# A change to a kernel

A Trainium2 kernel in raw Bass. Each change is traced through the code before it is run; then its result is given, and at the end why.

## The inputs

From the reference program:

~~~python
D_MODEL = 2048
BATCH = 1
SEQ = 256
DEPTH = 1
DEC_BATCH = 8
DEC_SEQ = 1
PAST_LEN = 2048
PAGE_SIZE = 128
F32 = jnp.float32
HEAD_DIM = 128
RET_HEADS = D_MODEL // (2 * HEAD_DIM)
NSA_HEADS = D_MODEL // (2 * HEAD_DIM)
NSA_KV_HEADS = 2
RET_W = RET_HEADS * HEAD_DIM
NSA_W = NSA_HEADS * HEAD_DIM
KV_W = NSA_KV_HEADS * HEAD_DIM
MIX_W = RET_W + NSA_W
RET_CHUNK = 128
RET_ROPE_THETA = 10000.0
ROPE_THETA = 500000.0
ROT_DIM = HEAD_DIM // 4
CMP_BLOCK = 64
SEL_TOPK = 16
WINDOW = 512
WIN_Q_BLOCK = 128
SEL_Q_BLOCK = 64
N_GROUPS = 4
EXPERTS_PER_GROUP = 8
N_EXPERTS = N_GROUPS * EXPERTS_PER_GROUP
EXPERT_TOPK = 2
D_EXPERT = 512
MOE_BLOCK = 128
LN_EPS = 1e-5
GN_EPS = 1e-5
NEG = -1e30
DEEPNORM_ALPHA = (2 * DEPTH) ** 0.25
DEEPNORM_BETA = (8 * DEPTH) ** -0.25
SPLITS = (RET_W, RET_W, RET_W, RET_W, NSA_W, KV_W, KV_W, KV_W, KV_W, KV_W, KV_W, NSA_HEADS * 3)
IN_W = sum(SPLITS)
kernel_name = 'retnet_nsa_hymba_hmoe_deepnorm_step'
~~~

The reference program's inputs, by name, type and shape:

~~~text
x_prompt: float32 [1, 256, 2048]
x_sample: float32 [8, 1, 2048]
cache_cmp_k: float32 [1, 160, 128, 2, 128]
cache_cmp_v: float32 [1, 160, 128, 2, 128]
cache_sel_k: float32 [1, 160, 128, 2, 128]
cache_sel_v: float32 [1, 160, 128, 2, 128]
cache_win_k: float32 [1, 8, 512, 2, 128]
cache_win_v: float32 [1, 8, 512, 2, 128]
state_ret: float32 [1, 8, 8, 128, 128]
page_table: int32 [8, 16]
w_in: float32 [1, 2048, 6680]
w_cmp_k: float32 [1, 64, 128]
w_cmp_v: float32 [1, 64, 128]
ret_gn_g: float32 [1, 1024]
w_o: float32 [1, 2048, 2048]
ln1_g: float32 [1, 2048]
ln1_b: float32 [1, 2048]
w_group: float32 [1, 2048, 4]
b_group: float32 [1, 4]
w_expert: float32 [1, 2048, 32]
b_expert: float32 [1, 32]
w_gate: float32 [1, 32, 2048, 512]
w_up: float32 [1, 32, 2048, 512]
w_down: float32 [1, 32, 512, 2048]
ln2_g: float32 [1, 2048]
ln2_b: float32 [1, 2048]
~~~

## The kernel

This version passes the check below. Parts that the changes do not touch are left out, as marked.

~~~python
from contextlib import ExitStack
import numpy as np
import concourse.bass as bass
from concourse import mybir
F32 = mybir.dt.float32
I32 = mybir.dt.int32
ALU = mybir.AluOpType
F32R = mybir.dt.float32r
ACT = mybir.ActivationFunctionType
AX_X = mybir.AxisListType.X
P = 128
D = 2048
KT = D // P
NP_TOK, NS_TOK = 256, 8
# ... lines 15 to 24 left out
CHUNK = 512
# ... lines 26 to 31 left out
BS = 32
# ... lines 33 to 158 left out
SLOT = 4 * CHUNK
# ... lines 160 to 181 left out
    arena, ps, ft, cst = m.arena, m.ps, m.xt, m.cst
# ... lines 183 to 218 left out
    S = {n: sem(n) for n in names.split()}
# ... lines 220 to 792 left out
def phase_s(nc, block, a, o, m, sem):
    arena, ps, xt, ident, tr = m.arena, m.ps, m.xt, m.cst[:, 0:P], m.s_t
# ... lines 795 to 804 left out
    prob, probw, prob_c = w(2, CHUNK + 4), w(2, P + 4), w(256)
# ... lines 806 to 816 left out
    keys_t = w(2, 5, CHUNK)
# ... lines 818 to 829 left out
    S = {n: sem(n) for n in names.split()}
# ... lines 831 to 961 left out
    def _(v):
# ... lines 963 to 980 left out
        def peaks(h):
            v.wait_ge(S["s_scored"], 8 * h + 8)
            v.scalar_tensor_tensor(prob[:, h, 0:CHUNK].rearrange("p (j k) -> p j k", j=4), ps[:, h, :].rearrange("p (j k) -> p j k", j=4),
# ... lines 984 to 1027 left out
        v.memset(prob[:, :, CHUNK:CHUNK + 4], NEG)
# ... lines 1029 to 1036 left out
        for h in (0, 1):
            v.scalar_tensor_tensor(prob[0:32, h, CHUNK:CHUNK + 4], ps[0:32, 3, 256 + 8 * h:260 + 8 * h], SCALE, s_("mine", 32)[:, 0:4], ALU.mult, ALU.add)
# ... lines 1039 to 1095 left out
    def _(pe):
# ... lines 1097 to 1133 left out
        def turn_probs(h):
# ... lines 1135 to 1138 left out
            pe.transpose(ps[0:4, 3, 128:160], prob[0:32, h, CHUNK:CHUNK + 4], ident[0:32, 0:32])
# ... lines 1140 to 1210 left out
                for h in (0, 1):
                    last = pe.matmul(ps[:, 3, 336 + 33 * h:369 + 33 * h], s_("to_half", 16)[:, h * P:(h + 1) * P], selrow[0:16, :],
                                     start=True, stop=True)
                last.then_inc(S["s_selb"], 1)
            if i == 10:
                turn_peaks(0)
            if i == 11:
                turn_back(0)
            if i == 12:
                totals(0)
            if i == 14:
                turn_probs(0)
        retained(range(0, 6))
        turn_peaks(1)
        values(0)
        turn_back(1)
        values(1)
        totals(1)
        values(2)
        turn_probs(1)
        values(3)
        values(4)
        fold(0)
        values(5)
        retained(range(6, NS_TOK)).then_inc(S["s_or"], 1)
        fold(1)
        values(6)
        pe.wait_ge(S["s_gated"], 1)
        pe.transpose(ps[:, 2, 256:320], o_n[0:64, :], id64).then_inc(S["s_ft"], 1)
        values(7)
        fold(2)
        fold(3).then_inc(S["s_ot"], 1)
def project_in(sp, a, m, n):
    slot = PLACE[n]
    sp.dma_start(view(m.arena, slot * SLOT, KT, P), a["w_o"].rearrange("(k p) n -> p k n", p=P)[:, :, n * P:(n + 1) * P]
                 ).then_inc(m.full[slot], 16)
def phase_m(nc, a, o, m, sem):
    arena, ps, xt = m.arena, m.ps, m.xt
    _, _, (cr, CR) = constants()
    r_ = lambda n, r=P: m.cr[0:r, CR[n][0]:CR[n][0] + CR[n][1]]
    ident = r_("ident")
    ring = view(arena, 0, NSLOT, SLOT)
    h = view(arena, H0, 3, D)
    ht = view(arena, LN0, KT, T)
    sums_y = view(arena, LN0, 2, D)
    w_r = view(arena, WR0, KT, NG + NE)
    n_lg = NG + NE
    lasting = Taker(arena, XT0 - 68, XT0)
    agg, rstd, shift, gb_x = lasting(3, 2), lasting(3), lasting(3), lasting(2, KT)
    code, ov_code, gate_w = lasting(2, 3), lasting(2, 3), lasting(2, 3)
    code_g = lasting(2, 3)
    late = Taker(arena, WR0, XT0 - 452)
    acc_s, ln_rows, same = late(CHUNK), late(2, CHUNK), late(P)
    fin, s_stat, s_mv, s_dev, s_nmean, s_rstd, same_32 = late(2, 4, 6), late(6), late(2), late(1), late(1), late(1), late(BS)
    sm, top = Taker(arena, TMP0, XT0 - 452), Taker(arena, XT0 - 452, XT0 - 68)
    stats = sm(3, KT, 6)
    gb_r, cols = sm(2, KT), sm(2, n_lg)
    spread, lg_t = top(2, n_lg), top(T)
    gb_in = sm(P)
    bias, lg = sm(n_lg), sm(3, n_lg)
    w_beta = view(arena, sm.at, KT, n_lg)
    gm, gs, tm, goh, pg = sm(3), sm(3), sm(3), sm(3, NG), sm(3, NG)
    el, sel = sm(3, NG, EPG), sm(3, EPG)
    em, es, m1, m2 = sm(3), sm(3), sm(3), sm(3)
    oh = [sm(3, EPG), sm(3, EPG)]
    e12 = [sm(3, NG, EPG), sm(3, NG, EPG)]
    both, sums = sm(3, NE), sm(2, NE)
    keys, above, wide, place = sm(NE), sm(NE), sm(NE), sm(NE)
    nb, scan = sm(NE), sm(2, NE)
    rank, ovb, more = sm(2, 3), sm(2, 3), sm(2, 3)
    over_f, order_f = sm(NOVER + 1), sm(NE - N_FIRST)
    hold = Taker(arena, XT0 - 452, XT0 - 68)
    hb, hs = hold(2 * P), hold(2, 2, BS)
    big = Taker(arena, XT0, END)
    xg, xs = big(4, P), big(KT, BS)
    pick, pick_w, pick_1 = big(3, P), big(3, P), big(3, P)
    ye = big(D)
    versus, stepped = view(ye, 0, NE, NE), view(ye, 0, len(STEPS), NE)
    ge, listed = view(ye, 0, NOVER, NE), view(ye, NOVER * NE, NE - N_FIRST, NE)
    at_block, in_block, prod = view(ye, 1536, 3, NE), view(ye, 1632, 3, NE), view(ye, 1728, 2, 3, NE)
    sel_t = m.sel_t
    names = (
        "c_in c_x0 c_x1 c_x2 c_x3 c_gbt c_gw c_cols c_spread c_hp c_tr c_stats c_rows_in c_lt c_lt_in c_mv c_std c_h c_lg c_gx c_sub c_exp c_e c_cum c_order c_idx "
        "used d_sel d_gath d_xg d_xt d_xm d_xs d_gu d_sil d_hb d_ht d_hs d_dn d_ye d_turn d_turned d_comb d_add d_ln d_spread d_ln_free "
        "d_pair d_paired o_code o_eq o_sel o_gath o_xg o_xt o_xm o_xs o_sil o_hb o_ht o_hs o_ye o_turn o_turned o_comb o_add o_used "
        "f_ln f_lnq f_y f_comb f_add f_total f_less f_sq f_std f_rs f_smv f_mean f_dev f_var f_sstd f_sub f_o f_so f_st ")
    S = {n: sem(n) for n in names.split()}
    full = m.full
    wg = a["w_gate"].rearrange("e (p k) f -> e p k f", p=P)
    wu = a["w_up"].rearrange("e (p k) f -> e p k f", p=P)
    wd = a["w_down"].rearrange("e (u p j) f -> e u p j f", p=P, j=2)
    n_wo = 16
    final_first = n_wo + 12 * (NE - 1)
    def chunk_slot(e, j):
        return PLACE[(n_wo + 12 * e + j) % NSLOT]
    n_pairs = 6 * NE
    def in_two(u):
        return chunk_slot(u // 6, u % 6 * 2) == NSLOT - 1
    def pair_landed(e, i):
        u = 6 * e + i
        return m.pair_full[u % N_PAIRS], 16 * sum(2 if in_two(v) else 1 for v in range(u % N_PAIRS, u + 1, N_PAIRS))
    def down_landed(e, f):
        if e == NE - 1 and f >= 2:
            return [(m.final_full[f - 2], 16)]
        return [] if f % 2 else [pair_landed(e, 4 + f // 2)]
    def over_pair(j):
        return (("gate", "up")[j // 2 % 2], j // 4 * 2 + j % 2) if j < 8 else ("down", j - 8)
    n_static = n_wo + 12 * NE
    last_use = {PLACE[c % NSLOT]: c for c in range(n_static)}
    by_use = sorted(range(NSLOT), key=lambda s: last_use[s])
    own, spare = by_use[0:5], by_use[5:]
    assert all(last_use[s] < final_first for s in own)
    ln2, squares, centred = [ring[:, s] for s in own[0:2]], ring[:, own[3]], ring[:, own[4]]
    ends = Taker(arena, own[2] * SLOT, (own[2] + 1) * SLOT)
    yq, sel_q = [ends(CHUNK), ends(CHUNK)], [ends(T_WIDE), ends(T_WIDE)]
    shares, total, less, spread_of = ends(2, 8), ends(2, 4), ends(2), ends(2)
    def over_slot(c):
        s = spare[c % len(spare)]
        fills = (s in PLACE[0:n_wo]) + 1 + c // len(spare)
        free = (S["used"], last_use[s] + 1) if c < len(spare) else (S["o_used"], c - len(spare) + 1)
        return s, 16 * fills, free
    position = POSITION
    ends_position = [b + 1 == NB or position[b + 1] != position[b] for b in range(NB)]
    held = [b for b in range(NB) if not ends_position[b]]
    n_units = 9
    final = NB - 1
    assert NB % 4 == 2 and ends_position[final] and ends_position[final - 1]
    def hidden_done(b):
        if b in held:
            return S["d_gu"], held.index(b) + 1
        return S["used"], n_wo + 12 * position[b] + 8
    def down_done(b):
        if b in held:
            return S["d_dn"], held.index(b) + 1
        return S["used"], n_wo + 12 * position[b] + 12
    h_by_k = [h[0:n, t].rearrange("p (k q) -> p k q", k=KT) for t, (_, n) in enumerate(TOK)]
    in_order = lambda t, n: h[0:n, t].rearrange("p (k q) -> p q k", k=KT)
    with nc.Block() as block:
        def extra(eng):
            eng.wait_ge(S["c_idx"], 1)
            return eng.value_load(m.over[0:1, NOVER:NOVER + 1], min_val=0, max_val=NOVER)
        @block.sync
        def _(sp):
            def one_weight(s, eid, j, landed):
                what, i = over_pair(j)
                if what == "down":
                    sp.dma_start(ring[:, s], wd[eid, i // 2, :, i % 2, :]).then_inc(landed, 16)
                else:
                    src = (wg if what == "gate" else wu)[eid, :, 4 * i:4 * i + 4, :]
                    sp.dma_start(ring[:, s].rearrange("p (k f) -> p k f", k=4), src).then_inc(landed, 16)
            def weight_pair(s, eid, i, landed):
                both = view(arena, s * SLOT, 2 * SLOT)
                if i >= 4:
                    sp.dma_start(both.rearrange("p (j f) -> p j f", j=2), wd[eid, i - 4]).then_inc(landed, 16)
                else:
                    src = (wg, wu)[i % 2][eid, :, i // 2 * 8:i // 2 * 8 + 8, :]
                    sp.dma_start(both.rearrange("p (k f) -> p k f", k=8), src).then_inc(landed, 16)
            for c in range(N_EARLY, n_wo):
                project_in(sp, a, m, c)
            for e in range(NE):
                eid = e
                if e == N_FIRST:
                    sp.wait_ge(S["c_order"], 1)
                if e >= N_FIRST:
                    eid = sp.value_load(m.order[0:1, e - N_FIRST:e - N_FIRST + 1], min_val=0, max_val=NE - 1)
                for i in range(6):
                    c, landed = n_wo + 12 * e + 2 * i, pair_landed(e, i)[0]
                    if 6 * e + i == n_pairs - 1:
                        for j in (0, 1):
                            sp.wait_ge(S["used"], c + j - NSLOT + 1)
                            one_weight(chunk_slot(e, 2 * i + j), eid, 2 * i + j, m.final_full[j])
                    elif in_two(6 * e + i):
                        for j in (0, 1):
                            sp.wait_ge(S["used"], c + j - NSLOT + 1)
                            one_weight(chunk_slot(e, 2 * i + j), eid, 2 * i + j, landed)
                    else:
                        sp.wait_ge(S["used"], c + 1 - NSLOT + 1)
                        weight_pair(chunk_slot(e, 2 * i), eid, i, landed)
            for k, name in enumerate(("ln2_g", "ln2_b")):
                sp.wait_ge(S["used"], last_use[own[k]] + 1)
                sp.dma_start(ln2[k], a[name].broadcast_to([P, D])).then_inc(S["f_ln"], 16)
            n_over = extra(sp)
            def over(i):
                with sp.If(n_over > i):
                    eid = sp.value_load(m.over[0:1, i:i + 1], min_val=0, max_val=NE - 1)
                    for j in range(12):
                        s, _, free = over_slot(12 * i + j)
                        sp.wait_ge(*free)
                        one_weight(s, eid, j, full[s])
                    if i + 1 < NOVER:
                        over(i + 1)
            over(0)
            for half in (0, 1):
                sp.wait_ge(S["f_o"], half + 1)
                cols = slice(half * D // 2, (half + 1) * D // 2)
                sp.dma_start(o["y_p"][0, 0:P, cols], sums_y[:, 0, cols]).then_inc(S["f_st"], 16)
            sp.wait_ge(S["f_so"], 1)
            for c in range(4):
                sp.dma_start(o["y_s"].rearrange("a b d -> (a b) d")[:, c * CHUNK:(c + 1) * CHUNK], acc_s[BS * c:BS * c + NS_TOK, :]
                             ).then_inc(S["f_st"], 16)
            sp.wait_ge(S["f_st"], 16 * 8)
        @block.gpsimd
        def _(pool):
            pool.wait_ge(S["d_ln_free"], 1)
            for j, name in enumerate(("ln1_g", "ln1_b")):
                for c in range(4):
                    pool.dma_start(ln_rows[BS * c:BS * c + 1, j, :], a[name][:, c * CHUNK:(c + 1) * CHUNK]).then_inc(S["d_ln"], 16)
# ... lines 1418 to 1424 stand in the diff
            A = nc.scalar
            for part in range(4):
                act.dma_start(ht[:, 4 * part:4 * part + 4, :],
                              a["x_t"].rearrange("p (k t) -> p k t", k=KT)[:, 4 * part:4 * part + 4, :]).then_inc(S[f"c_x{part}"], 16)
                if part == 0:
                    act.dma_start(m.cr, a["const_r"]).then_inc(S["c_in"], 16)
                    act.dma_start(w_r, a["w_r"].rearrange("p (k n) -> p k n", k=KT)).then_inc(S["c_in"], 16)
                    for j, name in enumerate(("ln1_g", "ln1_b")):
                        act.dma_start(gb_in[KT * j:KT * j + KT, :], a[name].rearrange("a (k p) -> (a k) p", p=P)).then_inc(S["c_in"], 16)
                        act.dma_start(gb_x[:, j, :], a[name].rearrange("a (p k) -> p (a k)", p=P)).then_inc(S["c_in"], 16)
                    act.dma_start(bias, a["b_r"].broadcast_to([P, n_lg])).then_inc(S["c_in"], 16)
            for n in range(KT):
                act.wait_ge(S["c_tr"], n + 1)
                if n == KT - 1:
                    act.wait_ge(S["c_lt"], 1)
                    A.copy(lg_t[0:n_lg, :], ps[0:n_lg, 4, 0:T]).then_inc(S["c_lt_in"], 1)
                    act.wait_ge(S["c_stats"], 1)
                eight = slice(n * P // KT, (n + 1) * P // KT)
                for t in (0, 1):
                    A.copy(in_order(t, P)[:, eight, :], ps[:, 2 + n % 2, t * P:(t + 1) * P].rearrange("p (q k) -> p q k", k=KT))
                A.copy(in_order(2, NS_TOK)[:, eight, :], ps[0:NS_TOK, 2 + n % 2, 2 * P:3 * P].rearrange("p (q k) -> p q k", k=KT)).then_inc(S["c_rows_in"], 1)
            act.wait_ge(S["c_mv"], 1)
            A.activation(rstd, agg[:, :, 1], ACT.Sqrt, bias=r_("eps")).then_inc(S["c_std"], 1)
            act.wait_ge(S["c_h"], 1)
            for t, (t0, n) in enumerate(TOK):
                A.activation(h[0:n, t], h[0:n, t], ACT.Identity, bias=shift[0:n, t:t + 1], scale=rstd[0:n, t:t + 1]).then_inc(S["c_h"], 1)
                if t == 0:
                    act.wait_ge(S["c_gx"], 1)
                    A.activation(pg, pg, ACT.Exp).then_inc(S["c_exp"], 1)
            act.wait_ge(S["c_sub"], 1)
            A.activation(m1, m1, ACT.Exp).then_inc(S["c_exp"], 1)
            def gathered(b):
                act.wait_ge(S["d_gath"], b + 1)
                A.copy(xg.rearrange("p k q -> p (k q)"), ps[:, 2, :]).then_inc(S["d_xg"], 1)
            def hidden(b):
                act.wait_ge(*hidden_done(b))
                A.activation(hb[64:P, :], ps[0:64, 0, 0:2 * P], ACT.Silu).then_inc(S["d_sil"], 1)
            def hidden_turned(b):
                act.wait_ge(S["d_ht"], b + 1)
                A.copy(hs.rearrange("p c u s -> p (c u s)"), ps[:, 1, 0:4 * BS]).then_inc(S["d_hs"], 1)
            def gates_turned(n, first, rows):
                act.wait_ge(S["d_turn"], n + 1)
                A.copy(sel_t[first:first + rows, 0:T], ps[0:rows, 5, 0:T]).then_inc(S["d_turned"], 1)
            def outputs(b, first):
                act.wait_ge(*down_done(b))
                for n in range(4):
                    last = A.copy(ye[first:first + BS, n * CHUNK:(n + 1) * CHUNK], ps[BS * n:BS * n + BS, 4, :])
                last.then_inc(S["d_ye"], 1)
            def over(i):
                with act.If(n_over > i):
                    act.wait_ge(S["o_gath"], i + 1)
                    A.copy(xg.rearrange("p k q -> p (k q)"), ps[:, 2, :]).then_inc(S["o_xg"], 1)
                    act.wait_ge(S["o_turn"], i + 1)
                    A.copy(sel_t[64:96, 0:T], ps[0:BS, 5, 0:T]).then_inc(S["o_turned"], 1)
                    act.wait_ge(S["o_used"], 12 * i + 8)
                    A.activation(hb[64:P, :], ps[0:64, 0, 0:2 * P], ACT.Silu).then_inc(S["o_sil"], 1)
                    act.wait_ge(S["o_ht"], i + 1)
                    A.copy(hs.rearrange("p c u s -> p (c u s)"), ps[:, 1, 0:4 * BS]).then_inc(S["o_hs"], 1)
                    act.wait_ge(S["o_used"], 12 * i + 12)
                    for n in range(4):
                        last = A.copy(ye[64:96, n * CHUNK:(n + 1) * CHUNK], ps[BS * n:BS * n + BS, 4, :])
                    last.then_inc(S["o_ye"], 1)
                    if i + 1 < NOVER:
                        over(i + 1)
            gathered(0)
            for b in range(NB):
                if b == HOIST:
                    n_over = extra(act)
                if b == final:
                    act.wait_ge(S["d_turn"], N_GROUP)
                    A.copy(sel_q[0][:, 0:T], ps[:, 5, 0:T])
                    A.copy(sel_q[1][:, 0:T], ps[:, 6, 0:T]).then_inc(S["d_turned"], 1)
                hidden(b)
                if b + 1 < NB:
                    gathered(b + 1)
                hidden_turned(b)
                if b % 4 == 1 and b < final:
                    gates_turned(b // 4, 0, P)
                if b == 0:
                    act.wait_ge(S["c_idx"], 1)
                if b < final - 1:
                    outputs(b, BS * (b % 4))
                elif b < final:
                    act.wait_ge(*down_done(b))
                    A.copy(yq[0], ps[:, 4, :]).then_inc(S["d_ye"], 1)
# ... lines 1510 to 1513 left out
            def totals(t):
                for c in range(4):
                    chunk = slice(c * CHUNK, (c + 1) * CHUNK)
# ... lines 1517 to 1541 left out
        def _(v):
# ... lines 1543 to 1562 left out
            for n in range(KT):
# ... lines 1564 to 1567 left out
                v.wait_ge(S["used"], n + 1)
# ... lines 1569 to 1647 left out
            v.tensor_tensor(pick_f, pick_wf, pick_1f, ALU.add).then_inc(S["d_sel"], 1)
# ... lines 1649 to 1657 left out
            def select(of, first, at, n, over=None):
# ... lines 1659 to 1678 left out
                last.then_inc(S["d_sel" if over is None else "o_sel"], 1)
# ... lines 1680 to 1685 left out
            def turned(b):
                v.wait_ge(S["d_xt"], b + 1)
                v.tensor_tensor(xs_4, turned_rows, per_row[0], ALU.mult).then_inc(S["d_xm"], 1)
                v.wait_ge(S["d_xm"], b + 1)
                v.tensor_tensor(xs_4, xs_4, per_row[1], ALU.add).then_inc(S["d_xs"], 1)
            def hidden(b):
                v.wait_ge(S["d_sil"], b + 1)
                v.tensor_tensor(hb[64:P, :], hb[64:P, :], ps[64:P, 0, 0:2 * P], ALU.mult).then_inc(S["d_hb"], 1)
            def add_unit(u):
                if u < 8:
                    out = sums_y[:, u // 4, u % 4 * CHUNK:(u % 4 + 1) * CHUNK]
# ... lines 1697 to 1699 left out
            def add_outputs(n):
                for u in range(n_units):
                    v.wait_ge(S["d_comb"], n_units * n + u + 1)
                    add_unit(u).then_inc(S["d_add"], 1)
            def own_added():
                for t in (0, 1):
                    v.wait_ge(S["d_pair"], t + 1)
                    for c in range(4):
                        out = sums_y[:, t, c * CHUNK:(c + 1) * CHUNK]
# ... lines 1709 to 1711 left out
            def residual(c):
                chunk = slice(c * CHUNK, (c + 1) * CHUNK)
                v.wait_ge(S["d_spread"], c + 1)
                for t, (_, n) in enumerate(TOK):
                    R = slice(0, n) if t < 2 else slice(BS * c, BS * c + n)
                    out = sums_y[R, t, chunk] if t < 2 else acc_s[R]
                    some = in_order(t, n)[:, c * CHUNK // KT:(c + 1) * CHUNK // KT, :]
# ... lines 1719 to 1721 left out
                last.then_inc(S["d_ln_free"], 1)
# ... lines 1723 to 1773 left out
            v.sem_inc(S["d_ln_free"], 1)
# ... lines 1775 to 1794 left out
            for b in range(NB):
# ... lines 1796 to 1799 left out
                if b == final:
                    v.wait_ge(S["d_ye"], final)
# ... lines 1802 to 1809 left out
                if b % 4 == 2 and b // 4 + 1 < N_GROUP:
                    v.wait_ge(S["d_turn"], b // 4 + 1)
# ... lines 1812 to 1829 left out
            for c in range(4):
                chunk = slice(c * CHUNK, (c + 1) * CHUNK)
# ... lines 1832 to 1842 left out
            done.link(v.scalar_tensor_tensor(acc_s, acc_s, s_nmean, ln_rows[:, 0, :], ALU.add, ALU.mult))
            v.scalar_tensor_tensor(acc_s, acc_s, s_rstd, ln_rows[:, 1, :], ALU.mult, ALU.add).then_inc(S["f_so"], 1)
            normed(1)
        @block.tensor
        def _(pe):
            def spare_products(count):
                for _ in range(count):
                    pe.matmul(ps[:, 7, :], ident, m.cr[:, 0:CHUNK], start=True, stop=True)
# ... lines 1851 to 1869 left out
            for n in range(KT):
# ... lines 1871 to 1883 left out
                last.then_inc(S["used"], 1)
# ... lines 1885 to 1916 left out
            def hidden(slots, landed, release, freed, between=None):
                for i in range(4):
# ... lines 1919 to 1923 left out
                    for kk in range(4):
                        k = 4 * i + kk
                        for q in range(4):
                            s, at = slots[first + 2 * (q // 2)], kk * CHUNK + q % 2 * (CHUNK // 2)
                            last = pe.matmul(ps[BS * q:BS * q + BS, 0, 0:CHUNK // 2], xs[:, kk * 4 + i, :], ring[:, s, at:at + CHUNK // 2],
# ... lines 1929 to 1938 left out
            def down(slots, landed, release, freed):
                for f in range(4):
                    for full_sem, filled in landed[f]:
                        pe.wait_ge(full_sem, filled)
                    for n in range(4):
                        last = pe.matmul(ps[BS * n:BS * n + BS, 4, :], hs[:, f % 2, f // 2, :], ring[:, slots[f], n * CHUNK:(n + 1) * CHUNK],
# ... lines 1945 to 1948 left out
            def unit(u, rows, bank):
                if u < 8:
                    t0, n = TOK[u // 4]
                    return pe.matmul(ps[:, bank, :], sel_t[rows, t0:t0 + n], ye[rows, u % 4 * CHUNK:(u % 4 + 1) * CHUNK], start=True, stop=True)
                for c in range(4):
                    last = pe.matmul(ps[BS * c:BS * c + BS, bank, :], sel_t[rows, 2 * P:T_WIDE], ye[rows, c * CHUNK:(c + 1) * CHUNK],
                                     start=True, stop=True)
                return last
            def combine(n, n_ye, n_turned, rows):
                pe.wait_ge(S["d_ye"], n_ye)
                pe.wait_ge(S["d_turned"], n_turned)
                if n == 0:
                    pe.wait_ge(S["d_ln_free"], 5)
                for u in range(n_units):
                    if n_units * n + u >= 3:
                        pe.wait_ge(S["d_add"], n_units * n + u - 2)
                    unit(u, rows, 5 + u % 3).then_inc(S["d_comb"], 1)
            def spread(c):
                pe.wait_ge(S["d_ln"], 128)
                if c:
                    pe.wait_ge(S["d_ln_free"], c + 1)
                row = slice(BS * c, BS * c + 1)
                for j in (0, 1):
                    last = pe.matmul(ps[:, 6 + j, :], r_("ones")[row, :], ln_rows[row, j, :], start=True, stop=True)
                last.then_inc(S["d_spread"], 1)
# ... lines 1974 to 1982 left out
            def own_sums(i):
                if i < 3:
                    pe.wait_ge(S["d_ye"], final)
                    pe.wait_ge(S["d_turned"], N_GROUP)
# ... lines 1987 to 2023 left out
            pe.wait_ge(S["d_sel"], 1)
            pe.wait_ge(S["c_h"], 4)
            gather(0).then_inc(S["d_gath"], 1)
            pe.wait_ge(S["d_xg"], 1)
            turn().then_inc(S["d_xt"], 1)
            for b in range(NB):
# ... lines 2030 to 2034 left out
                if b == final:
                    pe.wait_ge(S["d_add"], n_units * (N_GROUP - 1))
                    repeat_gates(0, 5)
                    repeat_gates(BS, 6).then_inc(S["d_turn"], 1)
                pe.wait_ge(S["d_xs"], b + 1)
                if b:
                    pe.wait_ge(S["d_hb"], b)
                last = hidden(slots[0:8], [landed[0:2], [], landed[2:4], []], release, S["used"],
                              own_sums if b == final else
                              (lambda i: combine(b // 4 - 1, b, b // 4, slice(0, P)) if i == 2 else None) if b % 4 == 0 and b else None)
                if not release:
                    last.then_inc(S["d_gu"], 1)
                if b + 1 < NB:
                    if (b + 1) % 4 == 0:
                        pe.wait_ge(S["d_sel"], (b + 1) // 4 + 2)
                    if b + 1 == N_FIRST:
                        pe.wait_ge(S["d_sel"], 2)
                    gather(BS * ((b + 1) % 4)).then_inc(S["d_gath"], 1)
                pe.wait_ge(S["d_hb"], b + 1)
                turn_hidden().then_inc(S["d_ht"], 1)
                if b + 1 < NB:
                    pe.wait_ge(S["d_xg"], b + 2)
                    turn().then_inc(S["d_xt"], 1)
                if b % 4 == 1 and b < final:
                    if b > 4:
                        pe.wait_ge(S["d_add"], n_units * (b // 4))
                    turn_gates(0, P).then_inc(S["d_turn"], 1)
                pe.wait_ge(S["d_hs"], b + 1)
                if b:
                    pe.wait_ge(S["d_ye"], b)
                last = down(slots[8:12], [down_landed(position[b], f) for f in range(4)], release, S["used"])
                if not release:
                    last.then_inc(S["d_dn"], 1)
                if b < 4:
                    spread(b)
            def last_sums():
                pe.wait_ge(S["f_y"], 1)
                def second_sum(c):
                    pe.matmul(ps[:, SUM_BANK + c, :], ident, sums_y[:, 1, c * CHUNK:(c + 1) * CHUNK], start=True, stop=False)
# ... lines 2074 to 2098 left out
        m.arena = ctx.enter_context(nc.sbuf_tensor("arena", [P, END], F32))
# ... lines 2100 to 2175 left out
~~~

## The check

Each version is built for the chip and then run in the instruction-level simulator with its race detector on. The run must end, and the outputs must be finite and agree with the reference within bounds. A version can fail by a data race, a semaphore race, a deadlock, NaN or inf, wrong values, a read of memory that it has not written, or a refusal by the build. The simulator fills memory that was never written with NaN and refuses most reads of bytes that still belong to an earlier tile.

## Change 1, to the kernel above

~~~diff
--- before.py
+++ after.py
@@ -1418,7 +1418,7 @@
             pool.wait_ge(S["d_ln_free"], 5)
             for j, name in enumerate(("ln2_g", "ln2_b")):
                 for c in range(4):
-                    pool.dma_start(ln_rows[BS * c:BS * c + BS, j, :], a[name][:, c * CHUNK:(c + 1) * CHUNK].broadcast_to([BS, CHUNK])
+                    pool.dma_start(ln_rows[BS * c:BS * c + NS_TOK, j, :], a[name][:, c * CHUNK:(c + 1) * CHUNK].broadcast_to([NS_TOK, CHUNK])
                                    ).then_inc(S["f_lnq"], 16)
         @block.scalar
         def _(act):
~~~

### Trace

1. The diff has one hunk, in the gpsimd queue after `pool.wait_ge(S["d_ln_free"], 5)`. The DMA that fills `ln_rows` with ln2_g and ln2_b now writes rows `BS*c` to `BS*c + NS_TOK` (8 rows) in place of `BS*c` to `BS*c + BS` (32 rows). The source broadcast shrinks from `[BS, CHUNK]` to `[NS_TOK, CHUNK]`. The semaphore `f_lnq` still gets 16 per DMA, 8 DMAs, 128 in all.

2. Shapes and legality. `ln_rows = late(2, CHUNK)` is [128, 2, 512]. The destination `ln_rows[BS*c:BS*c+8, j, :]` is [8, 512]: c=0 gives rows 0-7, c=1 32-39, c=2 64-71, c=3 96-103. The source `a[name][:, c*512:(c+1)*512]` is [1, 512] broadcast to [8, 512]. The shapes match. The slowest dim is 8, so fewer SDMA engines may take part. The Trainium skill's DMA page says the semaphore still reaches the full 16 whatever the number of engines, so a wait for 128 on `f_lnq` remains reachable.

3. Who reads `ln_rows` afterwards? Vector: `v.scalar_tensor_tensor(acc_s, acc_s, s_nmean, ln_rows[:, 0, :], ALU.add, ALU.mult)` and then `v.scalar_tensor_tensor(acc_s, acc_s, s_rstd, ln_rows[:, 1, :], ALU.mult, ALU.add)`. Both read all 128 partitions, so rows 8-31, 40-63, 72-95 and 104-127 are read and no longer written by these DMAs.

4. Did anything write those rows under that name before? The first gpsimd loop, `pool.dma_start(ln_rows[BS * c:BS * c + 1, j, :], ...)`, writes only rows 0, 32, 64 and 96. `spread(c)` reads `ln_rows[row, j, :]` with a single row. So within phase_m the printed lines put nothing in rows 8-31 and their like.

5. Are the bytes ever written under another name? `late = Taker(arena, WR0, XT0 - 452)` takes from WR0: `acc_s` 512 words, then `ln_rows` 1024 words, at WR0+512 to WR0+1536. `w_r = view(arena, WR0, KT, NG + NE)` covers 16*36 = 576 words from WR0, on all partitions, filled by `act.dma_start(w_r, ...)`. It covers `acc_s` and the first 64 words of `ln_rows[:, 0]`. The rest may fall under `sm` (TMP0), whose place relative to WR0 is left out, or under phase_s's use of `arena`, which is one tensor entered once by `sbuf_tensor`. The arena is a raw allocation, so no tile ownership changes there. Whether every word was written on every partition is not shown.

6. Do the unused rows of the result matter? The output reads `acc_s[BS*c:BS*c+NS_TOK, :]`, exactly rows 0-7 of each 32-block, which are the rows now written. The operation is per partition, so stray values in `ln_rows` rows 8-31 go only to `acc_s` rows 8-31. Nothing printed reads `acc_s` after `f_so` except that DMA. Values in the output stay right.

7. Could the stray rows be NaN or a read of unwritten memory? Other data in the arena would be finite floats or bits from earlier views. If some word was never written, the simulator's NaN fill is met by the vector read. The arena is heavily reused: phase_s works, the ring, LN0, and the projections overlay much of it. Integer or tag bits read as fp32 could also be large, and a product could overflow in rows nobody uses.

8. What about `acc_s` in those rows? `residual(c)` writes `acc_s[R]` with `R = slice(BS*c, BS*c + n)`, n = 8, so `acc_s` rows 8-31 are not written there. They hold `w_r` data in words 0-511, or results of `add_unit` for u=8, whose destination is in the left-out lines. The matmul of `unit` writes all 32 rows per c from `sel_t[rows, 2*P:T_WIDE]`, so full-row adds are likely. The unused rows of `acc_s` therefore already carry something before the change.

9. Races. The new DMA writes a subset of the former bytes, behind the same `d_ln_free` wait. The vector read of the remaining rows now needs order against their last writer. That writer is an earlier phase or an overlay of `w_r` or `sm`, and the DMA of `w_r` was waited by its consumers through `c_in`. The last writers under `sm` would be vector itself or engines synchronised long before. No new unordered pair appears in the printed lines.

10. Weighing. The count, shapes and output rows hold. The risk is the full-height read `ln_rows[:, 0, :]` over rows 8-31, 40-63, 72-95 and 104-127, which phase_m never writes by that name. Phase_m's `w_r` fill reaches only 64 of 1024 words. The original form filled 32 rows where 8 are output, consistent with the need to feed the full-height operation defined bytes. Against that, the arena is shared by long earlier phases that may have written these words with finite data. The first failure, if any, would be NaN or unwritten bytes met at that vector read; the forecast leans slightly to a pass, through leftover finite data, with the output rows closing correctness.

Verdict before the run: it passes the check (chance of passing: 57 in 100).

### Result

The version read memory that it had not written, or went out of bounds.

~~~text
RuntimeError: Attempt to read data for sbuf tensor arena (id: 7) accessed memory that's partially uninitialized
~~~

## Trying a fix

Steps 5, 7 and 10 name this risk; the "partially uninitialized" bytes of `arena` (id 7) are likely the `ln_rows` rows outside the four eights. They need one defined fill, ordered before both loads; the vector signal that opens `ln_rows` to the gpsimd queue can carry it.

~~~diff
--- before.py
+++ after.py
@@ -1772,5 +1772,5 @@
             done.link(v.tensor_copy(over_f[0:1, NOVER:NOVER + 1], endb[0:1, NE - 1:NE]))
             v.tensor_copy(m.over[0:1, :], over_f[0:1, :]).then_inc(S["c_idx"], 1)
-            v.sem_inc(S["d_ln_free"], 1)
+            v.memset(ln_rows, 0.0).then_inc(S["d_ln_free"], 1)
             done.link(v.memset(acc_s, 0.0))
             done.link(v.tensor_reduce(same_32, ident.rearrange("p (a r) -> p r a", a=4), AX_X, ALU.add))
~~~

The memset defines all 128 rows, and its completion gives the same single count, so the ln1 loads follow it and the narrow ln2 loads stay. The chain `d_ln_free`, `d_ln`, `d_spread` orders the fill before the final vector reads. The risk is an earlier scratch use of these bytes on rows that the ln1 loads never touched, in left-out lines; the signal already opened all 1024 columns, so this weighs little. Chance of passing: 87 in 100.

The patched version passed the check.

The run confirms that defined bytes in every row of `ln_rows` end the refusal; the patched version was not run on a chip. This cures the fault: in the dropped rows the full-height reads now meet zeros, and both narrow loads stay. The patch gives up an immediate signal, since the ln1 loads now also wait for the memset. What the Vector queue does around that signal rests on left-out lines, as the forecast partly admits.

## Why change 1 failed

The deciding rule is the check's: a Vector read of never-written bytes is refused, even where the result of those rows is never stored. The old DMA protected the full-height reads by filling all `BS` rows of each block, so its four blocks covered the 128 partitions that both `v.scalar_tensor_tensor` instructions take.

The refusal is the simulator's, and on a chip the stored rows should come out right: the Trainium skill's VectorE page makes each partition an independent lane, and the store takes `acc_s[BS * c:BS * c + NS_TOK, :]`, exactly the rows still loaded. No chip run shows this.

The trace in hindsight. Steps 3 and 4 reached the fault. Step 7 then let it go with "Other data in the arena would be finite floats", and step 10 leaned on "leftover finite data". No printed write to all those words on those partitions supports that; the overlay that step 5 computed, `w_r`, leaves 960 of the 1024 words of `ln_rows` uncovered. With the old DMA filling whole blocks to match `ln_rows[:, 0, :]`, the printed code already pointed to the refusal; full certainty needed the arena's earlier writes.

Step 9 was also loose: it supposed last writers for rows that, on the result, had none in part. Step 8's guess about unused `acc_s` rows rested on left-out lines; the printed `unit` does write all 32 rows per block in PSUM. Its statement that those rows hold `w_r` data was false: the patch's context shows `v.memset(acc_s, 0.0)` right after the first `d_ln_free` signal, which clears all of `acc_s` before `residual` can run. Steps 2 and 6 hold, and the pass of the patched version agrees with both.

To carry over. When a DMA is narrowed to the rows finally stored, check the partition range of every instruction that still reads the buffer, and name a writer for every word it reads in each dropped row rather than trust leftovers in a shared arena.
